# A change to a kernel

A Trainium2 kernel in Tile. Each change is traced through the code before it is run; then its result is given, and at the end why.

## The inputs

From the reference program:

~~~python
D_MODEL = 4096
BATCH = 1
SEQ = 256
DEPTH = 1
DEC_BATCH = 1
DEC_SEQ = 64
PAST_LEN = 128
CHUNK = 64
Q_BLOCK = 128
PLE_DIM = 256
EPS = 1e-6
SB_HEADS = 16
SB_HEAD_DIM = 128
D_SB = SB_HEADS * SB_HEAD_DIM
SSD_HEADS = 32
SSD_HEAD_DIM = 64
D_SSD = SSD_HEADS * SSD_HEAD_DIM
SSD_GROUPS = 8
SSD_STATE = 128
SSD_HPG = SSD_HEADS // SSD_GROUPS
CONV_WIDTH = 4
CONV_CH = D_SSD + 2 * SSD_GROUPS * SSD_STATE
D_MIX = D_SB + D_SSD
N_IN = 4 * D_SB + CONV_CH + D_SSD + SSD_HEADS
_SPLITS = (D_SB, 2 * D_SB, 3 * D_SB, 4 * D_SB, 4 * D_SB + CONV_CH, 4 * D_SB + CONV_CH + D_SSD)
kernel_name = 'hymba_stickbreak_ssd_stream_step'
_drawn_inputs = setup_inputs
def setup_inputs(seed: int = 0) -> dict:
    key = jax.random.key(seed)
    ks = jax.random.split(key, 24)
    f32 = jnp.float32
    nrm = lambda k, shape, s=1.0: jax.random.normal(k, shape, f32) * s
    gain = lambda k, n: 1.0 + 0.01 * jax.random.normal(k, (DEPTH, n), f32)
    dt0 = jnp.exp(jax.random.uniform(ks[13], (DEPTH, SSD_HEADS), f32) * (jnp.log(0.1) - jnp.log(0.001)) + jnp.log(0.001))
    return {
        'x_prompt': nrm(ks[0], (BATCH, SEQ, D_MODEL)),
        'x_sample': nrm(ks[1], (DEC_BATCH, DEC_SEQ, D_MODEL)),
        'cache_k': nrm(ks[2], (DEPTH, DEC_BATCH, PAST_LEN, SB_HEADS, SB_HEAD_DIM)),
        'cache_v': nrm(ks[3], (DEPTH, DEC_BATCH, PAST_LEN, SB_HEADS, SB_HEAD_DIM)),
        'state_conv': nrm(ks[4], (DEPTH, DEC_BATCH, CONV_WIDTH - 1, CONV_CH)),
        'state_ssd': nrm(ks[5], (DEPTH, DEC_BATCH, SSD_HEADS, SSD_HEAD_DIM, SSD_STATE), 0.5),
        'p_prompt': nrm(ks[6], (DEPTH, BATCH, SEQ, PLE_DIM)),
        'p_sample': nrm(ks[7], (DEPTH, DEC_BATCH, DEC_SEQ, PLE_DIM)),
        'norm_pre': gain(ks[8], D_MODEL),
        'norm_post': gain(ks[9], D_MODEL),
        'w_in': nrm(ks[10], (DEPTH, D_MODEL, N_IN), D_MODEL ** -0.5),
        'conv_w': nrm(ks[11], (DEPTH, CONV_WIDTH, CONV_CH), CONV_WIDTH ** -0.5),
        'conv_b': nrm(ks[12], (DEPTH, CONV_CH), 0.01),
        'dt_bias': dt0 + jnp.log(-jnp.expm1(-dt0)),
        'a_log': jnp.log(jax.random.uniform(ks[14], (DEPTH, SSD_HEADS), f32, 1.0, 16.0)),
        'd_skip': gain(ks[15], SSD_HEADS),
        'sb_norm': gain(ks[16], D_SB),
        'ssd_norm': gain(ks[17], D_SSD),
        'w_out': nrm(ks[18], (DEPTH, D_MIX, D_MODEL), D_MIX ** -0.5),
        'w_ple_gate': nrm(ks[19], (DEPTH, D_MODEL, D_MODEL), D_MODEL ** -0.5),
        'w_ple_proj': nrm(ks[20], (DEPTH, PLE_DIM, D_MODEL), PLE_DIM ** -0.5),
        'ple_norm': gain(ks[21], D_MODEL),
    }
def setup_inputs(seed=0):
    import zlib
    import numpy as np
    out = dict(_drawn_inputs(seed))
    spreads = {}
    factors = {'norm_pre': 3.609,
     'norm_post': 119.056,
     'conv_b': 14.35,
     'd_skip': 200.0,
     'sb_norm': 200.0,
     'ssd_norm': 200.0,
     'ple_norm': 200.0,
     'state_ssd': 3.822}
    for name, (base, spread) in spreads.items():
        noise = np.random.default_rng([zlib.crc32(name.encode()), seed]).standard_normal(out[name].shape)
        drawn = base * np.exp(spread * noise) if base else spread * noise
        out[name] = __import__('jax').numpy.asarray(drawn.astype(out[name].dtype))
    for name, factor in factors.items():
        out[name] = (out[name] * factor).astype(out[name].dtype)
    return out
~~~

## The kernel

This version passes the check below. Parts that the changes do not touch are left out, as marked.

~~~python
import math
from contextlib import ExitStack
import concourse.bass as bass
import concourse.tile as tile
from concourse import mybir
from concourse.masks import make_identity
from concourse._compat import with_exitstack
F32 = mybir.dt.float32
F32R = mybir.dt.float32r
AF = mybir.ActivationFunctionType
ALU = mybir.AluOpType
PSUM = bass.MemoryType.PSUM
DRAM = bass.MemoryType.DRAM
P = 128
D = 4096
TP = 256
TS = 64
T = TP + TS
NK = D // P
KG = 4
NG = NK // KG
NCOL = 256
SSDH = 32
EPS = 1e-6
OFF_K, OFF_V, OFF_G = 2048, 4096, 6144
OFF_X, OFF_B, OFF_C, OFF_Z, OFF_DT = 8192, 10240, 11264, 12288, 14336
PLE = 256
WIN = ((0, 128), (128, 256), (192, 320))
XE = 323
XS = 259
WINX = ((0, 128), (128, 256), (195, 323))
MASKED = -(2.0 ** 100)
CLAMP = -87.0
@with_exitstack
def hymba_step(
# ... lines 36 to 38 left out
    w_out, w_ple_gate, w_ple_proj, ple_norm,
    y_prompt, y_sample, k_prompt, v_prompt, conv_prompt, ssd_prompt,
    k_sample, v_sample, conv_sample, ssd_sample,
):
    nc = tc.nc
    V, S, G, PE, SY = nc.vector, nc.scalar, nc.gpsimd, nc.tensor, nc.sync
    const = ctx.enter_context(tc.tile_pool(name="const", bufs=1))
    statp = ctx.enter_context(tc.tile_pool(name="statp", bufs=4))
    actp = ctx.enter_context(tc.tile_pool(name="actp", bufs=NG))
    wp = ctx.enter_context(tc.tile_pool(name="wp", bufs=3))
    ps = ctx.enter_context(tc.tile_pool(name="ps", bufs=4, space=PSUM))
    dram = ctx.enter_context(tc.tile_pool(name="dram", bufs=1, space=DRAM))
    phase = ExitStack()
    const1 = phase.enter_context(tc.tile_pool(name="const1", bufs=1))
    pool = {"wk": phase.enter_context(tc.tile_pool(name="wk1", bufs=1)),
            "ug": phase.enter_context(tc.tile_pool(name="ug1", bufs=4)), "w": 13, "cols": 328}
    S.preload_act_table_set("natural_log_exp_and_others")
    def small(shape=None, dtype=F32):
        return pool["wk"].tile(list(shape or (P, pool["cols"])), dtype, tag="w", name="w", bufs=pool["w"])
    def big(dtype=F32):
        return pool["wk"].tile([P, 512], dtype, tag="b", name="b", bufs=7)
    def nat():
        return pool["wk"].tile([P, 3, P], F32, tag="nat", name="nat", bufs=6)
    def keep(cols=328):
        return pool["wk"].tile([P, cols], F32, tag="keep", name="keep", bufs=8)
    def aux():
        return ps.tile([P, 512], F32, tag="aux", name="aux", bufs=4)
    def group():
        return pool["ug"].tile([P, KG, T], F32, tag="ug", name="ug")
    def stat(shape=(P, T)):
        return statp.tile(list(shape), F32, tag="stat", name="stat")
    ident = const.tile([P, P], F32, name="ident")
    make_identity(nc, ident)
    ones = const.tile([P, P], F32, name="ones")
    V.memset(ones, 1.0)
    ones_r = const1.tile([P, P], F32R, name="ones_r")
    V.tensor_copy(ones_r, ones)
    eps = const.tile([P, 1], F32, name="eps")
    V.memset(eps, EPS)
    tiny = const.tile([P, 1], F32, name="tiny")
    V.memset(tiny, 2.0 ** -62)
    shift = const.tile([P, 1], F32, name="shift")
    V.memset(shift, -62.0 * math.log(2.0))
    gt = const1.tile([P, P], F32, name="gt")
    G.memset(gt, 1.0)
    G.affine_select(out=gt, in_=gt, compare_op=ALU.is_gt, fill=0.0, base=0, pattern=[[-1, P]], channel_multiplier=1)
    stack = const.tile([P, 64], F32, name="stack")
    V.tensor_add(stack, ident[:, 0:64], ident[:, 64:128])
    gt_r = const1.tile([P, P], F32R, name="gt_r")
    V.tensor_copy(gt_r, gt)
    fold = const1.tile([64, 32], F32, name="fold")
    V.tensor_add(fold, ident[0:64, 0:32], ident[0:64, 32:64])
    cap = const1.tile([P, 512], F32, name="cap")
    G.memset(cap, -MASKED)
    for c0, n, base in ((0, 128, 0), (320, 128, 0), (448, 64, 64)):
        G.affine_select(out=cap[:, c0:c0 + n], in_=cap[:, c0:c0 + n], compare_op=ALU.is_gt,
                        fill=MASKED, base=base, pattern=[[1, n]], channel_multiplier=-1)
    G.memset(cap[0:64, 448:512], MASKED)
    le = const1.tile([P, 448], F32, name="le")
    G.memset(le, 1.0)
    for c0, n, base in ((0, 128, 0), (256, 128, 0), (384, 64, 64)):
        G.affine_select(out=le[:, c0:c0 + n], in_=le[:, c0:c0 + n], compare_op=ALU.is_ge,
                        fill=0.0, base=base, pattern=[[1, n]], channel_multiplier=-1)
    G.memset(le[0:64, 384:448], 0.0)
    late = const1.tile([P, 1], F32, name="late")
    G.memset(late, 1.0)
    G.memset(late[0:64, :], 0.0)
    def columns(pool_, parts, name):
        rows = small((P, P))
        r = 0
        for ap in parts:
            n = ap.shape[0]
            SY.dma_start(rows[r:r + n, :], ap)
            r += n
        pt = aux()
        PE.transpose(pt[:, 0:r], rows[0:r, :], ident[0:r, 0:r])
        out = pool_.tile([P, r], F32, name=name)
        V.tensor_copy(out, pt[:, 0:r])
        return out
    def rowsof(ap):
        return ap.rearrange("(t p) -> t p", p=P)
    n_pre = columns(const, [rowsof(norm_pre[0])], "n_pre")
    def weights(src, kg, c0, nk=KG):
        raw = wp.tile([P, nk, NCOL], F32, tag="raw", name="raw", bufs=4)
        SY.dma_start(raw, src[kg * nk * P:(kg + 1) * nk * P, c0:c0 + NCOL].rearrange("(k p) c -> p k c", p=P))
        hi = wp.tile([P, nk, NCOL], F32R, tag="whi", name="whi")
        lo = wp.tile([P, nk, NCOL], F32R, tag="wlo", name="wlo")
        S.copy(hi, raw)
        V.tensor_sub(lo, raw, hi.bitcast(F32))
        return hi, lo
    def three(out, whi, wlo, xhi, xlo, start, stop):
        PE.matmul(out, whi, xhi, start=start, stop=False)
        PE.matmul(out, whi, xlo, start=False, stop=False)
        PE.matmul(out, wlo, xhi, start=False, stop=stop)
    pending = []
    def start(gen, delay=0):
        pending.append([gen, delay])
    def tick():
        for p in list(pending):
            if p[1] > 0:
                p[1] -= 1
                continue
            try:
                p[1] = (next(p[0]) or 1) - 1
            except StopIteration:
                pending.remove(p)
    def drain():
        while pending:
            tick()
    def project(specs, acts, nk=KG, order=range(NG), ticks=True):
        accs = [[ps.tile([P, 512], F32, tag=tag, name="acc", bufs=4)[:, 0:T] for _ in range(2)] for *_, tag in specs]
        ahead = weights(specs[0][0], order[0], specs[0][1], nk)
        for kg in order:
            xhi, xlo = acts(kg)
            for n, ((src, c0, _), acc) in enumerate(zip(specs, accs)):
                if n == 1 and kg != order[-1]:
                    acts(order[order.index(kg) + 1])
                whi, wlo = ahead or weights(src, kg, c0, nk)
                ahead = None
                for f in range(2):
                    for j in range(nk):
                        fs = slice(f * P, (f + 1) * P)
                        three(acc[f], whi[:, j, fs], wlo[:, j, fs], xhi[:, j, :], xlo[:, j, :],
                              kg == order[0] and j == 0, kg == order[-1] and j == nk - 1)
            if ticks:
                tick()
        return accs
    def act_group():
        return (actp.tile([P, KG, T], F32R, tag="ahi", name="ahi"),
                actp.tile([P, KG, T], F32R, tag="alo", name="alo"))
    def rsqrt_mean(out, total, n, shape):
        v, t = stat(shape), stat(shape)
        S.activation(out, total, AF.Ln, scale=1.0 / n, bias=eps)
        V.tensor_scalar(v, total, 1.0 / n, EPS, ALU.mult, ALU.add)
        S.activation(out, out, AF.Exp, scale=-0.5)
        V.tensor_mul(t, out, out)
        V.scalar_tensor_tensor(out=t, in0=t, scalar=-0.5, in1=v, op0=ALU.mult, op1=ALU.mult)
        V.scalar_tensor_tensor(out=out, in0=t, scalar=1.5, in1=out, op0=ALU.add, op1=ALU.mult)
    def factor_of(sqs, n):
        r = stat()
        pt = aux()
        for i, sq in enumerate(sqs):
            PE.matmul(pt[:, 0:T], ones, sq, start=i == 0, stop=i == len(sqs) - 1)
        rsqrt_mean(r, pt[:, 0:T], n, (P, T))
        return r
    def square(sq, t, soon):
        if soon:
            S.activation(sq, t, AF.Square)
        else:
            G.tensor_mul(sq, t, t)
    class Squares:
        def __init__(self, count):
            self.count, self.n, self.sum, self.apart = count, 0, stat(), []
        def add(self, make):
            soon = self.n >= self.count - 2
            if self.n == 0:
                make(self.sum, soon)
            else:
                sq = small()[:, 0:T]
                make(sq, soon)
                if self.n < self.count - 1:
                    G.tensor_add(self.sum, self.sum, sq)
                else:
                    self.apart.append(sq)
            self.n += 1
        def parts(self):
            return [self.sum] + self.apart
    xt_dram = dram.tile([P, NK, T], F32, name="xt_dram")
    u_dram = dram.tile([P, 16, T], F32, name="u_dram")
    m_rows = dram.tile([T, D], F32, name="m_rows")
    t_rows = dram.tile([T, D], F32, name="t_rows")
    ssq = const1.tile([P, 3, NG], F32, name="ssq")
# ... lines 211 to 215 left out
        cs = slice(g * KG * P, (g + 1) * KG * P)
# ... lines 217 to 246 left out
    rx = const1.tile([P, T], F32, name="rx")
    def token_factors():
        rxn, tot = (const1.tile([P, 3], F32, name=n) for n in ("rxn", "tot"))
        V.reduce_sum(tot, ssq, axis=mybir.AxisListType.X)
        rsqrt_mean(rxn, tot, D, (P, 3))
        pt = aux()
        for w, (a, b) in enumerate(((0, 128), (128, 256), (256, 320))):
            n = b - a
            diag = small((P, P))
            V.tensor_scalar_mul(diag[0:n, 0:n], ident[0:n, 0:n], rxn[0:n, w:w + 1])
            PE.matmul(pt[:, a:b], ones[0:n, :], diag[0:n, 0:n], start=True, stop=True)
        V.tensor_copy(rx, pt[:, 0:T])
# ... lines 259 to 265 left out
    def gate_in(g):
        e = small()[:, 0:g.shape[-1]]
        V.tensor_scalar_max(e, g, CLAMP)
        return e
# ... lines 270 to 283 left out
    def silu(g):
        gate_out([gate_in(g)], [g], [g])
    u_groups = [None] * 8
    usq = [Squares(16), None]
    def put_u(i, ap_mul):
        if i % KG == 0:
            u_groups[i // KG] = group()
        if i == 16:
            usq[1] = Squares(16)
        u = u_groups[i // KG][:, i % KG, :]
        ap_mul(u)
        usq[i // 16].add(lambda sq, soon: square(sq, u, soon))
        if i >= 16 and i % KG == KG - 1:
            SY.dma_start(u_dram[:, i - 16 - KG + 1:i - 16 + 1, :], u_groups[i // KG])
    def to_rows(t, h, dst_p, dst_s, n):
        yield 1
        pt = aux()
        for w, (a, b) in enumerate(WIN):
            PE.transpose(pt[:, w * P:(w + 1) * P], t[:, a:b], ident)
        S.copy(n, pt[:, 0:3 * P].rearrange("p (w d) -> p w d", w=3))
        SY.dma_start(dst_p[0, 0].rearrange("(w p) h d -> p w h d", p=P)[:, :, h, :], n[:, 0:2, :])
        SY.dma_start(dst_s[0, 0, :, h, :], n[64:128, 2, :])
    def heads(ip):
        c0 = ip * NCOL
        hs = (ip * 2, ip * 2 + 1)
        qs, kts, vns, gss = [], [], [], []
        if ip == 0:
            q_accs, k_accs, v_accs = qkv0
        else:
            (q_accs,) = project([(w_in[0], c0, "acc")], load_h)
        for acc in q_accs:
            q = small()[:, 0:T]
            V.scalar_tensor_tensor(out=q, in0=acc, scalar=float(P) ** -0.5, in1=rx, op0=ALU.mult, op1=ALU.mult)
            qs.append(q)
        if ip:
            (k_accs,) = project([(w_in[0], OFF_K + c0, "acc")], load_h)
        for i, acc in enumerate(k_accs):
            t = small()[:, 0:T]
            V.tensor_mul(t, acc, rx)
            kts.append(t)
            start(to_rows(t, hs[i], k_prompt, k_sample, nat()), i)
        cks, cvs = [], []
        for h in hs:
            ck, cv = keep(P), keep(P)
            SY.dma_start(ck, cache_k[0, 0, :, h, :])
            SY.dma_start(cv, cache_v[0, 0, :, h, :])
            cks.append(ck)
            cvs.append(cv)
        if ip:
            (v_accs,) = project([(w_in[0], OFF_V + c0, "acc")], load_h)
        for i, acc in enumerate(v_accs):
            t = small()[:, 0:T]
            V.tensor_mul(t, acc, rx)
            vns.append(nat())
            start(to_rows(t, hs[i], v_prompt, v_sample, vns[i]), 2 * i)
            start(stick(hs[i], i, qs[i], kts[i], vns[i], cks[i], cvs[i], gss), 4 * i)
        if ip == 7:
            start(premix())
        for acc in project([(w_in[0], OFF_G + c0, "acc")], load_h)[0]:
            gr = small()[:, 0:T]
            V.tensor_mul(gr, acc, rx)
            silu(gr)
            gss.append(gr)
    def stick(h, i, q, k, vn, ck, cv, gss):
        pt = aux()
        PE.transpose(pt[:, 0:P], ck, ident)
        ckt = keep(P)
        S.copy(ckt, pt[:, 0:P])
        yield 1
        z = aux()
        PE.matmul(z[:, 0:256], k[:, 0:128], q[:, 0:256], start=True, stop=True)
        PE.matmul(z[:, 256:320], ckt, q[:, 256:320], start=True, stop=True)
        PE.matmul(z[:, 320:448], k[:, 128:256], q[:, 128:256], start=True, stop=True)
        PE.matmul(z[:, 448:512], k[:, 192:320], q[:, 256:320], start=True, stop=True)
        zm, l, sp = big(), big(), big()
        V.tensor_tensor(out=zm, in0=z, in1=cap, op=ALU.min)
        S.activation(l, zm, AF.Abs)
        S.activation(l, l, AF.Exp, scale=-1.0)
        S.activation(l, l, AF.Ln, bias=1.0)
        V.scalar_tensor_tensor(out=sp, in0=zm, scalar=0.0, in1=l, op0=ALU.max, op1=ALU.add)
        V.scalar_tensor_tensor(out=zm, in0=zm, scalar=0.0, in1=l, op0=ALU.min, op1=ALU.subtract)
        hi, lo = big(F32R), big(F32R)
        S.copy(hi, sp)
        V.tensor_sub(lo, sp, hi.bitcast(F32))
        yield 2
        later = aux()
        PE.matmul(later, gt_r, hi, start=True, stop=False)
        PE.matmul(later[:, 128:320], ones_r, hi[:, 320:512], start=False, stop=False)
        PE.matmul(later, gt_r, lo, start=False, stop=False)
        PE.matmul(later[:, 128:320], ones_r, lo[:, 320:512], start=False, stop=True)
        V.tensor_sub(zm, zm, later)
        S.activation(sp, zm, AF.Exp)
        yield 1
        while len(gss) <= i:
            yield 1
        o = aux()
        PE.matmul(o[:, 0:256], vn[:, 0, :], sp[:, 0:256], start=True, stop=False)
        PE.matmul(o[:, 128:256], vn[:, 1, :], sp[:, 320:448], start=False, stop=True)
        PE.matmul(o[:, 256:320], cv, sp[:, 256:320], start=True, stop=False)
        PE.matmul(o[:, 256:320], vn[:, 2, :], sp[:, 448:512], start=False, stop=True)
        put_u(h, lambda u: V.tensor_mul(u, o[:, 0:T], gss[i]))
    dt = const1.tile([P, 3, SSDH], F32, name="dt")
    dta = const1.tile([P, 3, SSDH], F32, name="dta")
    dend = const1.tile([P, 3, SSDH], F32, name="dend")
    dtah = const1.tile([P, 3, SSDH], F32R, name="dtah")
    dtal = const1.tile([P, 3, SSDH], F32R, name="dtal")
    bd = const1.tile([P, 16], F32, name="bd")
    dsk = const1.tile([P, 16], F32, name="dsk")
    ctail = const1.tile([P, 6, 32], F32, name="ctail")
    def steps():
        dtb = small((P, SSDH))
        SY.dma_start(dtb, dt_bias[0:1, :].broadcast_to([P, SSDH]))
        al = small((P, SSDH))
        SY.dma_start(al, a_log[0:1, :].broadcast_to([P, SSDH]))
        S.activation(al, al, AF.Exp)
        dpair = d_skip[0].rearrange("(u h) -> h u", h=2)
        for half in range(2):
            SY.dma_start(dsk[half * 64:(half + 1) * 64, :], dpair[half:half + 1, :].broadcast_to([64, 16]))
        dt_acc = aux()[:, 0:T]
        for kg in range(NG):
            part = small((P, KG, SSDH))
            SY.dma_start(part, w_in[0][kg * KG * P:(kg + 1) * KG * P,
                                       OFF_DT:OFF_DT + SSDH].rearrange("(k p) c -> p k c", p=P))
            hl = big(F32R).rearrange("p (k c) -> p k c", k=KG)
            G.memset(hl[:, :, 64:128].bitcast(F32), 0.0)
            S.copy(hl[:, :, 0:32], part)
            V.tensor_sub(hl[:, :, 32:64], part, hl[:, :, 0:32].bitcast(F32))
            yield 1
            for j in range(KG):
                for i, x in enumerate(load_h(kg)):
                    PE.matmul(dt_acc, hl[:, j, :], x[:, j, :], start=kg == j == i == 0,
                              stop=kg == NG - 1 and j == KG - 1 and i == 1)
        both = small()[0:64, 0:T]
        V.tensor_mul(both, dt_acc[0:64, :], rx[0:64, :])
        yield 1
        pt = aux()
        acc = pt[:, 0:3 * SSDH].rearrange("p (w h) -> p w h", w=3)
        for w, (a, b) in enumerate(WIN):
            PE.matmul(acc[:, w, :], both[:, a:b], fold, start=True, stop=True)
        r = small()[:, 0:96]
        r3 = r.rearrange("p (w h) -> p w h", w=3)
        V.tensor_add(r3, acc, dtb.unsqueeze(1).broadcast_to([P, 3, SSDH]))
        e, s, s2, p = (small()[:, 0:96] for _ in range(4))
        S.activation(e, r, AF.Abs)
        S.activation(e, e, AF.Exp, scale=-1.0)
        V.tensor_scalar_add(s, e, 2.0)
        V.reciprocal(s, s)
        V.tensor_mul(s, s, e)
        V.tensor_mul(s2, s, s)
        V.tensor_scalar(p, s2, 2.0 / 17, 2.0 / 15, ALU.mult, ALU.add)
        for d in (13, 11, 9, 7, 5, 3, 1):
            V.tensor_mul(p, p, s2)
            V.tensor_scalar_add(p, p, 2.0 / d)
        V.tensor_mul(p, p, s)
        dt2 = dt.rearrange("p w h -> p (w h)")
        V.scalar_tensor_tensor(out=dt2, in0=r, scalar=0.0, in1=p, op0=ALU.max, op1=ALU.add)
        V.tensor_scalar_mul(dt[:, 2, :], dt[:, 2, :], late)
        for w in range(3):
            V.scalar_tensor_tensor(out=dta[:, w, :], in0=dt[:, w, :], scalar=-1.0, in1=al,
                                   op0=ALU.mult, op1=ALU.mult)
        S.copy(dtah, dta)
        V.tensor_sub(dtal, dta, dtah.bitcast(F32))
        yield 3
        pt = aux()
        acc = pt[:, 0:3 * SSDH].rearrange("p (w h) -> p w h", w=3)
        PE.matmul(acc[:, 0, :], gt, dta[:, 0, :], start=True, stop=False)
        PE.matmul(acc[:, 0, :], ones, dta[:, 1, :], start=False, stop=True)
        PE.matmul(acc[:, 1:3, :], gt, dta[:, 1:3, :], start=True, stop=True)
        S.activation(dend, acc, AF.Exp)
        pt = aux()
        d2 = dta[:, 2, :].rearrange("p (u h) -> p u h", h=2)
        for half in range(2):
            PE.matmul(pt[half * 64:(half + 1) * 64, 0:16], ones[:, 0:64], d2[:, :, half], start=True, stop=True)
        S.activation(bd, pt[:, 0:16], AF.Exp)
    def conv(acc, ct, out):
        ext = small()
        G.memset(ext[:, 0:3], 0.0)
        G.tensor_copy(ext[:, 259:262], vec2[:, 32:128].rearrange("p (j t) -> p j t", t=32)[:, :, ct])
# ... lines 462 to 464 left out
        G.tensor_copy(ctail[:, 3:6, ct], ext[:, 323:326])
        c = small()[:, 0:XE]
        V.tensor_scalar(c, ext[:, 0:XE], vec3[:, ct:ct + 1], cvb[:, ct:ct + 1], ALU.mult, ALU.add)
        for j in range(1, 4):
            V.scalar_tensor_tensor(out=c, in0=ext[:, j:j + XE], scalar=vec3[:, j * 32 + ct:j * 32 + ct + 1],
                                   in1=c, op0=ALU.mult, op1=ALU.add)
        gate_out([gate_in(c)], [c], [out])
    def natural(src):
        pt = aux()
        for w, (a, b) in enumerate(WINX):
            PE.transpose(pt[:, w * P:(w + 1) * P], src[:, a:b], ident)
        return pt[:, 0:3 * P].rearrange("p (w d) -> p w d", w=3)
    def ssd_pair(gp):
        bcs = []
        for off, ct0 in ((OFF_B, 16), (OFF_C, 24)):
            for i, acc in enumerate(project([(w_in[0], off + gp * NCOL, "acc")], load_h)[0]):
                t = keep()
                conv(acc, ct0 + gp * 2 + i, t[:, 0:XE])
                bcs.append(t)
        made = [{}, {}]
        for i in range(2):
            start(group_prep(gp * 2 + i, bcs[i], bcs[2 + i], made[i]), 4 * i)
        for i in range(2):
            ssd_group(gp * 2 + i, made[i])
    def group_prep(g, bt, ct, made):
        h0 = small((P, 2, P))
        SY.dma_start(h0, state_ssd[0, 0].rearrange("(u a) p n -> (a p) u n", a=2)[:, g * 2:g * 2 + 2, :])
        yield 1
        bn = nat()
        S.copy(bn, natural(bt))
        yield 1
        pt = aux()
        for i in range(2):
            PE.transpose(pt[:, i * P:(i + 1) * P], h0[:, i, :], ident)
        h0t = small((P, 2, P))
        S.copy(h0t, pt[:, 0:256].rearrange("p (u n) -> p u n", u=2))
        yield 1
        pt = aux()
        PE.matmul(pt[:, 0:256], bt[:, 0:128], ct[:, 0:256], start=True, stop=True)
        PE.matmul(pt[:, 256:384], bt[:, 128:256], ct[:, 128:256], start=True, stop=True)
        PE.matmul(pt[:, 384:448], bt[:, 195:323], ct[:, XS:XE], start=True, stop=True)
        cb = big()
        V.tensor_mul(cb[:, 0:448], pt[:, 0:448], le)
        G.tensor_copy(cb[:, 448:512], ct[:, XS:XE])
        made.update(h0=h0, h0t=h0t, bn=bn, cb=cb)
    def ssd_group(g, made):
        ys, zs = {}, []
        for i, acc in enumerate(project([(w_in[0], OFF_X + g * NCOL, "acc")], load_h)[0]):
            t = keep()
            conv(acc, g * 2 + i, t[:, 0:XE])
            start(ssd_heads(g * 2 + i, i, t, made, ys), 2 + 2 * i)
        for i, acc in enumerate(project([(w_in[0], OFF_Z + g * NCOL, "acc")], load_h)[0]):
            z = small()[:, 0:T]
            V.tensor_mul(z, acc, rx)
            silu(z)
            zs.append(z)
        start(put_units(g, ys, zs))
    def put_units(g, ys, zs):
        for i in range(2):
            while i not in ys:
                yield 1
            put_u(16 + g * 2 + i, lambda u: V.tensor_mul(u, ys[i], zs[i]))
    def ssd_heads(u, i, xt, made, ys):
        while not made:
            yield 1
        cb, bn, h0, h0t = made["cb"], made["bn"], made["h0"][:, i, :], made["h0t"][:, i, :]
        xn = natural(xt)
        hs = slice(2 * u, 2 * u + 2)
        xdt, xde = nat(), nat()
        for w in range(3):
            def wide(t):
                return t[:, w, hs].unsqueeze(2).broadcast_to([P, 2, 64])
            def split(t):
                return t[:, w, :].rearrange("p (h d) -> p h d", h=2)
            V.tensor_mul(split(xdt), split(xn), wide(dt))
            V.tensor_mul(split(xde), split(xdt), wide(dend))
        wts = []
        for half in range(2):
            h = 2 * u + half
            gh, gl = big(F32R), big(F32R)
            for out, part in ((gh, dtah), (gl, dtal)):
                for c0, c1, w in ((0, 256, 0), (256, 384, 1), (384, 448, 2)):
                    V.tensor_scalar_mul(out[:, c0:c1], le[:, c0:c1], part[:, w, h:h + 1].bitcast(F32))
            yield 1
            if half == 0:
                st = aux()
                PE.matmul(st[:, 0:P], xde[:, 0, :], bn[:, 0, :], start=True, stop=False)
                PE.matmul(st[:, 0:P], xde[:, 1, :], bn[:, 1, :], start=False, stop=True)
                PE.matmul(st[:, P:2 * P], xde[:, 2, :], bn[:, 2, :], start=True, stop=True)
                so = small((P, 2, P))
                S.copy(so[:, 0, :], st[:, 0:P])
                V.scalar_tensor_tensor(out=so[:, 1, :], in0=h0, scalar=bd[:, u:u + 1], in1=st[:, P:2 * P],
                                       op0=ALU.mult, op1=ALU.add)
                for k, dst in enumerate((ssd_prompt, ssd_sample)):
                    SY.dma_start(dst[0, 0].rearrange("(u a) p n -> (a p) u n", a=2)[:, u, :], so[:, k, :])
            df = aux()
            PE.matmul(df[:, 0:448], gt_r, gh[:, 0:448], start=True, stop=False)
            PE.matmul(df[:, 0:448], gt_r, gl[:, 0:448], start=False, stop=False)
            PE.matmul(df[:, 128:256], ones_r, gh[:, 256:384], start=False, stop=False)
            PE.matmul(df[:, 128:256], ones_r, gl[:, 256:384], start=False, stop=True)
            PE.matmul(df[:, 448:512], ones_r, gh[:, 384:448], start=True, stop=False)
            PE.matmul(df[:, 448:512], ones_r, gl[:, 384:448], start=False, stop=True)
            wt = big()
            S.activation(wt, df, AF.Exp)
            V.tensor_mul(wt, wt, cb)
            wts.append(wt)
        yield 1
        y = aux()
        for half, wt in enumerate(wts):
            ph = slice(half * 64, half * 64 + 64)
            PE.matmul(y[ph, 0:256], xdt[:, 0, ph], wt[:, 0:256], start=True, stop=False)
            PE.matmul(y[ph, 128:256], xdt[:, 1, ph], wt[:, 256:384], start=False, stop=True)
            PE.matmul(y[ph, 256:320], xdt[:, 2, ph], wt[:, 384:448], start=True, stop=False)
            PE.matmul(y[ph, 256:320], h0t[:, ph], wt[:, 448:512], start=False, stop=True)
        out = small()[:, 0:T]
        for a, b, xo in ((0, 256, 0), (256, 320, XS)):
            V.scalar_tensor_tensor(out=out[:, a:b], in0=xt[:, xo:xo + b - a], scalar=dsk[:, u:u + 1],
                                   in1=y[:, a:b], op0=ALU.mult, op1=ALU.add)
        ys[i] = out
    factors = {}
    def ssd_factor():
        while usq[1].n < 16:
            yield 1
        yield 4
        factors["ssd"] = factor_of(usq[1].parts(), 2048)
    start(steps())
# ... lines 591 to 594 left out
    def conv_tails():
        yield 1
        for i, dst in enumerate((conv_prompt, conv_sample)):
            pt = aux()
            PE.transpose(pt[0:96, 0:P], ctail[:, 3 * i:3 * i + 3, :].rearrange("p j t -> p (j t)"), ident)
            co = small()[0:96, 0:P]
            S.copy(co, pt[0:96, 0:P])
            SY.dma_start(dst[0, 0].rearrange("j (t p) -> (j t) p", p=P), co)
    start(conv_tails())
    mixed = (4, 5, 6, 7, 0, 1, 2, 3)
    m_parts = {}
    u_rows = {}
    def fetch_u(g):
        if 4 <= g < NG and g not in u_rows:
            u_rows[g] = [nat().rearrange("p w d -> p (w d)")[:, 0:T] for _ in range(KG)]
            for j, u in enumerate(u_rows[g]):
                SY.dma_start(u, u_dram[:, g * KG + j - 16, :])
    def load_mix(g):
        if g in m_parts:
            return m_parts[g]
        if g == 0:
            drain()
# ... lines 617 to 619 left out
        for j in range(KG):
            i = g * KG + j
            if i < 16:
                u, nw, r = u_groups[g][:, j, :], n_sb[:, i:i + 1], factors["sb"]
            else:
                u, nw, r = u_rows[g][j], n_ssd[:, i - 16:i - 15], factors["ssd"]
            V.scalar_tensor_tensor(out=u, in0=u, scalar=nw, in1=r, op0=ALU.mult, op1=ALU.mult)
            S.copy(ahi[:, j, :], u)
            V.tensor_sub(alo[:, j, :], u, ahi[:, j, :].bitcast(F32))
        m_parts[g] = (ahi, alo)
        fetch_u(g + 1)
        return m_parts[g]
    def premix():
        fetch_u(mixed[0])
        yield 4
        for g in mixed[:2]:
            load_mix(g)
            yield 2
    for ip in range(1, 8):
        heads(ip)
    m_joint = project([(w_out[0], 0, "acc"), (w_out[0], NCOL, "acc"), (w_out[0], 2 * NCOL, "aux")], load_mix, order=mixed)
    phase.close()
    pool["wk"] = ctx.enter_context(tc.tile_pool(name="wk2", bufs=1))
    pool["ug"] = ctx.enter_context(tc.tile_pool(name="ug2", bufs=NG))
    pool["w"], pool["cols"] = 10, T
    def two(dtype=F32, bufs=4):
        return pool["wk"].tile([P, 2, T], dtype, tag="two", name="two", bufs=bufs)
    phi, plo = (pool["wk"].tile([P, 2, T], F32R, tag="pl", name="pl", bufs=2) for _ in range(2))
    def load_p():
        pa = two()[:, :, 0:PLE]
        SY.dma_start(pa, p_prompt[0, 0].rearrange("(w p) c -> p w c", p=P))
        pb = two()[0:TS, 0, 0:PLE]
        SY.dma_start(pb, p_sample[0, 0])
        yield 6
        for j in range(2):
            js = slice(j * P, (j + 1) * P)
            pt = aux()
            PE.transpose(pt[:, 0:128], pa[:, 0, js], ident)
            PE.transpose(pt[:, 128:256], pa[:, 1, js], ident)
            PE.transpose(pt[:, 256:320], pb[:, js], ident[0:TS, 0:TS])
            S.copy(phi[:, j, :], pt[:, 0:T])
            V.tensor_sub(plo[:, j, :], pt[:, 0:T], phi[:, j, :].bitcast(F32))
    start(load_p())
    m_groups = []
    msq = Squares(NK)
    def to_token_rows(fp, src, dst):
        t = two()
        for k in range(2):
            V.transpose(out=t[:, k, :], in_=src[:, k, :])
        yield 2
        for k in range(2):
            for a in range(4):
                f0 = fp * NCOL + k * P + 32 * a
                SY.dma_start(dst[:, f0:f0 + 32].rearrange("(b i) j -> i b j", i=32),
                             t[32 * a:32 * a + 32, k, :].rearrange("p (b j) -> p b j", j=32))
    def put_m(f, acc):
        if f % KG == 0:
            m_groups.append(group())
        msq.add(lambda sq, _: S.activation(sq, acc, AF.Square))
        S.activation(m_groups[-1][:, f % KG, :], acc, AF.Copy, scale=n_post[:, f:f + 1])
    for fp in range(16):
        accs = m_joint[fp] if fp < 3 else project([(w_out[0], fp * NCOL, "acc")], load_mix, order=mixed)[0]
        for i, acc in enumerate(accs):
            put_m(fp * 2 + i, acc)
        start(to_token_rows(fp, m_groups[-1][:, fp % 2 * 2:fp % 2 * 2 + 2, :], m_rows), 1)
    embedded = []
    def embed():
        fp = len(embedded)
        (accs,) = project([(w_ple_proj[0], fp * NCOL, "aux")], lambda kg: (phi, plo), nk=2, order=(0,), ticks=False)
        e = pool["wk"].tile([P, 2, T], F32, tag="e", name="e", bufs=5)
        for i, acc in enumerate(accs):
            S.copy(e[:, i, :], acc)
        embedded.append([e[:, 0, :], e[:, 1, :]])
    embed()
    r_m = factor_of(msq.parts(), D)
# ... lines 695 to 697 left out
    def load_x2(g):
        if g < len(x_parts):
            return x_parts[g]
        ahi, alo = act_group()
        mg = m_groups[g]
        for j in range(KG):
            if j % 2 == 0:
                xt = two()
                SY.dma_start(xt, xt_dram[:, g * KG + j:g * KG + j + 2, :])
            m = mg[:, j, :]
            V.tensor_mul(m, m, r_m)
            (G if j % 2 else V).tensor_add(m, m, xt[:, j % 2, :])
            S.copy(ahi[:, j, :], m)
            V.tensor_sub(alo[:, j, :], m, ahi[:, j, :].bitcast(F32))
        x_parts.append((ahi, alo))
        return x_parts[g]
    gsq = Squares(NK)
    def put_pair(fp, gates, es):
        t = two()
        gate_out(gates, es, gates)
        for i, s in enumerate(gates):
            gsq.add(lambda sq, soon: square(sq, s, soon))
        for i, s in enumerate(gates):
            S.activation(t[:, i, :], s, AF.Copy, scale=n_ple[:, fp * 2 + i:fp * 2 + i + 1])
        start(to_token_rows(fp, t, t_rows), 1)
    joint = project([(w_ple_gate[0], 0, "acc"), (w_ple_gate[0], NCOL, "acc"), (w_ple_gate[0], 2 * NCOL, "aux")], load_x2)
    base, late_rows = [], []
    def load_rows(t, prompt, sample, g, ws=(0, 1, 2), to=None):
        cs = slice(g * 512, (g + 1) * 512)
        for w in ws:
            c0, n = w * 512 if to is None else to, 256 if w == 2 else 512
            SY.dma_start(t[:, c0:c0 + n], sample[:, cs].rearrange("t (u c) -> u t c", u=2) if w == 2
                         else prompt[w * P:(w + 1) * P, cs])
    def add_scaled(out, w, rows, factors):
        c0, n = w * 512, 256 if w == 2 else 512
        V.scalar_tensor_tensor(out=out[:, c0:c0 + n], in0=rows[:, 0:n], scalar=factors[:, w:w + 1],
                               in1=out[:, c0:c0 + n], op0=ALU.mult, op1=ALU.add)
    def rows_tile(make):
        return make.rearrange("p k t -> p (k t)")
    def make_base():
        r_tok = const.tile([P, 3], F32, name="r_tok")
        for w in range(3):
            n = 64 if w == 2 else P
            d = small((P, n))
            V.tensor_mul(d, r_m[:, w * P:w * P + n], stack if w == 2 else ident)
            V.reduce_sum(r_tok[:, w:w + 1], d, axis=mybir.AxisListType.X)
        yield 1
        for g in range(NG):
            t = rows_tile(group())
            load_rows(t, x_prompt[0], x_sample[0], g)
            for w in range(3):
                mt = rows_tile(two())
                load_rows(mt, m_rows[0:TP], m_rows[TP:T], g, (w,), 0)
                yield 2
                add_scaled(t, w, mt, r_tok)
            base.append(t)
    def fetch_rows():
        yield 4
        for g in range(NG - 1):
            late_rows.append(rows_tile(actp.tile([P, KG, T], F32, tag=("ahi", "alo")[g % 2], name="rows")))
            load_rows(late_rows[-1], t_rows[0:TP], t_rows[TP:T], g)
            if g % 2:
                yield 1
    def put_joint():
        for fp in range(3):
            put_pair(fp, joint[fp], embedded[fp])
            yield 1
            embed()
            yield 1
    joint = [[gate_in(acc) for acc in accs] for accs in joint]
    start(put_joint())
    start(make_base(), 2)
    for fp in range(3, 16):
        if fp == 15:
            start(fetch_rows(), 1)
        (accs,) = project([(w_ple_gate[0], fp * NCOL, "acc")], load_x2)
        put_pair(fp, [gate_in(acc) for acc in accs], embedded[fp])
        if fp + 5 < 16:
            embed()
    drain()
    late_rows.append(rows_tile(actp.tile([P, KG, T], F32, tag="alo", name="rows")))
    load_rows(late_rows[-1], t_rows[0:TP], t_rows[TP:T], NG - 1)
    r_g = const.tile([P, 3], F32, name="r_g")
    total, last = gsq.parts()
    pt = aux()
    for w, (a, b) in enumerate(((0, 128), (128, 256), (256, 320))):
        for half in range(2 if w == 2 else 1):
            rows = pt[half * 64:half * 64 + b - a, w:w + 1]
            PE.matmul(rows, total[:, a:b], ones[:, 0:1], start=True, stop=False)
            PE.matmul(rows, last[:, a:b], ones[:, 0:1], start=False, stop=True)
    rsqrt_mean(r_g, pt[:, 0:3], D, (P, 3))
    for g, (t, y) in enumerate(zip(late_rows, base)):
        cs = slice(g * 512, (g + 1) * 512)
        for w in range(3):
            add_scaled(y, w, t[:, w * 512:], r_g)
        SY.dma_start(y_prompt[0][:, cs].rearrange("(w p) c -> p w c", p=P),
                     y[:, 0:1024].rearrange("p (w c) -> p w c", w=2))
        S.dma_start(y_sample[0][:, cs].rearrange("t (u c) -> u t c", u=2), y[:, 1024:1280])
_INS = ['x_prompt', 'x_sample', 'cache_k', 'cache_v', 'state_conv', 'state_ssd', 'p_prompt', 'p_sample',
        'norm_pre', 'norm_post', 'w_in', 'conv_w', 'conv_b', 'dt_bias', 'a_log', 'd_skip', 'sb_norm', 'ssd_norm',
        'w_out', 'w_ple_gate', 'w_ple_proj', 'ple_norm']
_OUTS = [((1, 256, 4096), 'float32'), ((1, 64, 4096), 'float32'),
         ((1, 1, 256, 16, 128), 'float32'), ((1, 1, 256, 16, 128), 'float32'),
         ((1, 1, 3, 4096), 'float32'), ((1, 1, 32, 64, 128), 'float32'),
         ((1, 1, 64, 16, 128), 'float32'), ((1, 1, 64, 16, 128), 'float32'),
         ((1, 1, 3, 4096), 'float32'), ((1, 1, 32, 64, 128), 'float32')]
def kernel(**inputs):
# ... lines 805 to 808 left out
    from concourse.bass_utils import run_bass_kernel_spmd as _run
    nc = _bacc.Bacc("TRN2", target_bir_lowering=False, num_devices=1)
    arrays, args = {}, []
    for name in _INS:
        a = _np.ascontiguousarray(inputs[name])
        arrays[f"in_{name}_dram"] = a
        args.append(nc.dram_tensor(f"in_{name}_dram", a.shape, _mybir.dt.from_np(a.dtype), kind="ExternalInput").ap())
    for i, (shape, dtype) in enumerate(_OUTS):
        dt = _mybir.dt.from_np(_np.dtype(dtype))
        args.append(nc.dram_tensor(f"out_{i}_dram", shape, dt, kind="ExternalOutput").ap())
    with _tile.TileContext(nc) as tc:
        hymba_step(tc, *args)
    r = _run(nc, [arrays], core_ids=[0])
    return tuple(r.results[0][f"out_{i}_dram"] for i in range(len(_OUTS)))
~~~

## The check

Each version is built for the chip and then run in the instruction-level simulator with its race detector on. The run must end, and the outputs must be finite and agree with the reference within bounds. A version can fail by a data race, a semaphore race, a deadlock, NaN or inf, wrong values, a read of memory that it has not written, or a refusal by the build. The simulator fills memory that was never written with NaN and refuses most reads of bytes that still belong to an earlier tile. Tile gives a tile its slot at its first write; tiles of one tag take their slots in the order in which the code first writes them, while other ready work may be reordered; a deadlock over slots is found when the kernel is built.

## Change 1, to the kernel above

~~~diff
--- before.py
+++ after.py
@@ -56,7 +56,7 @@
     def small(shape=None, dtype=F32):
         return pool["wk"].tile(list(shape or (P, pool["cols"])), dtype, tag="w", name="w", bufs=pool["w"])
     def big(dtype=F32):
-        return pool["wk"].tile([P, 512], dtype, tag="b", name="b", bufs=7)
+        return pool["wk"].tile([P, 512], dtype, tag="b", name="b", bufs=6)
     def nat():
         return pool["wk"].tile([P, 3, P], F32, tag="nat", name="nat", bufs=6)
     def keep(cols=328):
@@ -385,8 +385,8 @@
     dt = const1.tile([P, 3, SSDH], F32, name="dt")
     dta = const1.tile([P, 3, SSDH], F32, name="dta")
     dend = const1.tile([P, 3, SSDH], F32, name="dend")
-    dtah = const1.tile([P, 3, SSDH], F32R, name="dtah")
-    dtal = const1.tile([P, 3, SSDH], F32R, name="dtal")
+    off = const1.tile([P, SSDH, 16], F32, name="off")
+    sums_dram = dram.tile([SSDH, 512], F32, name="sums_dram")
     bd = const1.tile([P, 16], F32, name="bd")
     dsk = const1.tile([P, 16], F32, name="dsk")
     ctail = const1.tile([P, 6, 32], F32, name="ctail")
@@ -441,9 +441,42 @@
         for w in range(3):
             V.scalar_tensor_tensor(out=dta[:, w, :], in0=dt[:, w, :], scalar=-1.0, in1=al,
                                    op0=ALU.mult, op1=ALU.mult)
-        S.copy(dtah, dta)
-        V.tensor_sub(dtal, dta, dtah.bitcast(F32))
-        yield 3
+        tri = small((P, P))
+        V.tensor_copy(tri, le[:, 0:P])
+        for c in range(1, 4):
+            G.memset(tri[0:32 * c, 32 * c:32 * c + 32], 0.0)
+        yield 1
+        pt = aux()
+        PE.matmul(pt[0:32, 0:128], dta[:, 0, :], tri, start=True, stop=True)
+        PE.matmul(pt[0:32, 128:256], dta[:, 1, :], tri, start=True, stop=True)
+        PE.matmul(pt[0:32, 256:320], dta[:, 2, :], tri[:, 64:128], start=True, stop=True)
+        sums = big()
+        S.copy(sums[0:32, 0:256], pt[0:32, 0:256])
+        V.tensor_copy(sums[0:32, 256:448], pt[0:32, 128:320])
+        V.tensor_copy(sums[0:32, 448:512], pt[0:32, 256:320])
+        SY.dma_start(sums_dram, sums[0:32, :])
+        pt = aux()
+        acc = pt.rearrange("p (k h) -> p k h", k=16)
+        after = small((P, P))
+        V.tensor_scalar_mul(after, gt, -1.0)
+        for c in range(4):
+            mat = small((P, P))
+            V.tensor_copy(mat, le[:, 0:P])
+            if c:
+                V.tensor_copy(mat[0:32 * c, :], after[0:32 * c, :])
+            early = small((P, P))
+            G.memset(early, 0.0)
+            if c:
+                G.memset(early[0:32 * c, :], -1.0)
+            yield 1
+            PE.matmul(acc[:, c, :], mat, dta[:, 0, :], start=True, stop=True)
+            PE.matmul(acc[:, 8 + c, :], mat, dta[:, 1, :], start=True, stop=True)
+            if c >= 2:
+                PE.matmul(acc[:, 10 + c, :], mat, dta[:, 2, :], start=True, stop=True)
+                PE.matmul(acc[:, 12 + c, :], early, dta[:, 2, :], start=True, stop=True)
+            PE.matmul(acc[:, 4 + c, :], after, dta[:, 0, :], start=True, stop=False)
+            PE.matmul(acc[:, 4 + c, :], early, dta[:, 1, :], start=False, stop=True)
+        V.tensor_copy(off, acc.rearrange("p k h -> p h k"))
         pt = aux()
         acc = pt[:, 0:3 * SSDH].rearrange("p (w h) -> p w h", w=3)
         PE.matmul(acc[:, 0, :], gt, dta[:, 0, :], start=True, stop=False)
@@ -538,44 +571,37 @@
                 return t[:, w, :].rearrange("p (h d) -> p h d", h=2)
             V.tensor_mul(split(xdt), split(xn), wide(dt))
             V.tensor_mul(split(xde), split(xdt), wide(dend))
-        wts = []
+        sums = []
         for half in range(2):
-            h = 2 * u + half
-            gh, gl = big(F32R), big(F32R)
-            for out, part in ((gh, dtah), (gl, dtal)):
-                for c0, c1, w in ((0, 256, 0), (256, 384, 1), (384, 448, 2)):
-                    V.tensor_scalar_mul(out[:, c0:c1], le[:, c0:c1], part[:, w, h:h + 1].bitcast(F32))
-            yield 1
-            if half == 0:
-                st = aux()
-                PE.matmul(st[:, 0:P], xde[:, 0, :], bn[:, 0, :], start=True, stop=False)
-                PE.matmul(st[:, 0:P], xde[:, 1, :], bn[:, 1, :], start=False, stop=True)
-                PE.matmul(st[:, P:2 * P], xde[:, 2, :], bn[:, 2, :], start=True, stop=True)
-                so = small((P, 2, P))
-                S.copy(so[:, 0, :], st[:, 0:P])
-                V.scalar_tensor_tensor(out=so[:, 1, :], in0=h0, scalar=bd[:, u:u + 1], in1=st[:, P:2 * P],
-                                       op0=ALU.mult, op1=ALU.add)
-                for k, dst in enumerate((ssd_prompt, ssd_sample)):
-                    SY.dma_start(dst[0, 0].rearrange("(u a) p n -> (a p) u n", a=2)[:, u, :], so[:, k, :])
-            df = aux()
-            PE.matmul(df[:, 0:448], gt_r, gh[:, 0:448], start=True, stop=False)
-            PE.matmul(df[:, 0:448], gt_r, gl[:, 0:448], start=False, stop=False)
-            PE.matmul(df[:, 128:256], ones_r, gh[:, 256:384], start=False, stop=False)
-            PE.matmul(df[:, 128:256], ones_r, gl[:, 256:384], start=False, stop=True)
-            PE.matmul(df[:, 448:512], ones_r, gh[:, 384:448], start=True, stop=False)
-            PE.matmul(df[:, 448:512], ones_r, gl[:, 384:448], start=False, stop=True)
-            wt = big()
-            S.activation(wt, df, AF.Exp)
-            V.tensor_mul(wt, wt, cb)
-            wts.append(wt)
+            t = big()
+            SY.dma_start(t, sums_dram[2 * u + half:2 * u + half + 1, :].broadcast_to([P, 512]))
+            sums.append(t)
+        yield 1
+        st = aux()
+        PE.matmul(st[:, 0:P], xde[:, 0, :], bn[:, 0, :], start=True, stop=False)
+        PE.matmul(st[:, 0:P], xde[:, 1, :], bn[:, 1, :], start=False, stop=True)
+        PE.matmul(st[:, P:2 * P], xde[:, 2, :], bn[:, 2, :], start=True, stop=True)
+        so = small((P, 2, P))
+        S.copy(so[:, 0, :], st[:, 0:P])
+        V.scalar_tensor_tensor(out=so[:, 1, :], in0=h0, scalar=bd[:, u:u + 1], in1=st[:, P:2 * P],
+                               op0=ALU.mult, op1=ALU.add)
+        for k, dst in enumerate((ssd_prompt, ssd_sample)):
+            SY.dma_start(dst[0, 0].rearrange("(u a) p n -> (a p) u n", a=2)[:, u, :], so[:, k, :])
+        for half, t in enumerate(sums):
+            t16 = t.rearrange("p (k c) -> p k c", k=16)
+            V.tensor_sub(t16, t16, off[:, 2 * u + half, :].unsqueeze(2).broadcast_to([P, 16, 32]))
+            V.tensor_scalar_min(t, t, 0.0)
+            S.activation(t, t, AF.Exp)
+            V.tensor_mul(t, t, cb)
         yield 1
         y = aux()
-        for half, wt in enumerate(wts):
-            ph = slice(half * 64, half * 64 + 64)
-            PE.matmul(y[ph, 0:256], xdt[:, 0, ph], wt[:, 0:256], start=True, stop=False)
-            PE.matmul(y[ph, 128:256], xdt[:, 1, ph], wt[:, 256:384], start=False, stop=True)
-            PE.matmul(y[ph, 256:320], xdt[:, 2, ph], wt[:, 384:448], start=True, stop=False)
-            PE.matmul(y[ph, 256:320], h0t[:, ph], wt[:, 448:512], start=False, stop=True)
+        pieces = ((0, 256, 0, 0, True, False), (128, 256, 256, 1, False, True),
+                  (256, 320, 384, 2, True, False), (256, 320, 448, 3, False, True))
+        for a, b, c, w, first_, last_ in pieces:
+            for half, wt in enumerate(sums):
+                ph = slice(half * 64, half * 64 + 64)
+                PE.matmul(y[ph, a:b], h0t[:, ph] if w == 3 else xdt[:, w, ph], wt[:, c:c + b - a],
+                          start=first_, stop=last_)
         out = small()[:, 0:T]
         for a, b, xo in ((0, 256, 0), (256, 320, XS)):
             V.scalar_tensor_tensor(out=out[:, a:b], in0=xt[:, xo:xo + b - a], scalar=dsk[:, u:u + 1],
@@ -637,6 +663,16 @@
             yield 2
     for ip in range(1, 8):
         heads(ip)
+    def to_token_rows(fp, src, dst):
+        t = two()
+        for k in range(2):
+            V.transpose(out=t[:, k, :], in_=src[:, k, :])
+        yield 2
+        for k in range(2):
+            for a in range(4):
+                f0 = fp * NCOL + k * P + 32 * a
+                SY.dma_start(dst[:, f0:f0 + 32].rearrange("(b i) j -> i b j", i=32),
+                             t[32 * a:32 * a + 32, k, :].rearrange("p (b j) -> p b j", j=32))
     m_joint = project([(w_out[0], 0, "acc"), (w_out[0], NCOL, "acc"), (w_out[0], 2 * NCOL, "aux")], load_mix, order=mixed)
     phase.close()
     pool["wk"] = ctx.enter_context(tc.tile_pool(name="wk2", bufs=1))
@@ -644,6 +680,7 @@
     pool["w"], pool["cols"] = 10, T
     def two(dtype=F32, bufs=4):
         return pool["wk"].tile([P, 2, T], dtype, tag="two", name="two", bufs=bufs)
+        start(to_token_rows(fp, m_groups[-1][:, fp % 2 * 2:fp % 2 * 2 + 2, :], m_rows), 1)
     phi, plo = (pool["wk"].tile([P, 2, T], F32R, tag="pl", name="pl", bufs=2) for _ in range(2))
     def load_p():
         pa = two()[:, :, 0:PLE]
@@ -662,16 +699,6 @@
     start(load_p())
     m_groups = []
     msq = Squares(NK)
-    def to_token_rows(fp, src, dst):
-        t = two()
-        for k in range(2):
-            V.transpose(out=t[:, k, :], in_=src[:, k, :])
-        yield 2
-        for k in range(2):
-            for a in range(4):
-                f0 = fp * NCOL + k * P + 32 * a
-                SY.dma_start(dst[:, f0:f0 + 32].rearrange("(b i) j -> i b j", i=32),
-                             t[32 * a:32 * a + 32, k, :].rearrange("p (b j) -> p b j", j=32))
     def put_m(f, acc):
         if f % KG == 0:
             m_groups.append(group())
@@ -681,7 +708,6 @@
         accs = m_joint[fp] if fp < 3 else project([(w_out[0], fp * NCOL, "acc")], load_mix, order=mixed)[0]
         for i, acc in enumerate(accs):
             put_m(fp * 2 + i, acc)
-        start(to_token_rows(fp, m_groups[-1][:, fp % 2 * 2:fp % 2 * 2 + 2, :], m_rows), 1)
     embedded = []
     def embed():
         fp = len(embedded)
@@ -726,8 +752,11 @@
         cs = slice(g * 512, (g + 1) * 512)
         for w in ws:
             c0, n = w * 512 if to is None else to, 256 if w == 2 else 512
-            SY.dma_start(t[:, c0:c0 + n], sample[:, cs].rearrange("t (u c) -> u t c", u=2) if w == 2
-                         else prompt[w * P:(w + 1) * P, cs])
+            if w < 2:
+                SY.dma_start(t[:, c0:c0 + n], prompt[w * P:(w + 1) * P, cs])
+                continue
+            for u in range(2):
+                SY.dma_start(t[u * TS:(u + 1) * TS, c0:c0 + n], sample[:, g * 512 + u * n:g * 512 + (u + 1) * n])
     def add_scaled(out, w, rows, factors):
         c0, n = w * 512, 256 if w == 2 else 512
         V.scalar_tensor_tensor(out=out[:, c0:c0 + n], in0=rows[:, 0:n], scalar=factors[:, w:w + 1],
@@ -792,7 +821,9 @@
             add_scaled(y, w, t[:, w * 512:], r_g)
         SY.dma_start(y_prompt[0][:, cs].rearrange("(w p) c -> p w c", p=P),
                      y[:, 0:1024].rearrange("p (w c) -> p w c", w=2))
-        S.dma_start(y_sample[0][:, cs].rearrange("t (u c) -> u t c", u=2), y[:, 1024:1280])
+        for u in range(2):
+            S.dma_start(y_sample[0][:, g * 512 + u * NCOL:g * 512 + (u + 1) * NCOL],
+                        y[u * TS:(u + 1) * TS, 1024:1280])
 _INS = ['x_prompt', 'x_sample', 'cache_k', 'cache_v', 'state_conv', 'state_ssd', 'p_prompt', 'p_sample',
         'norm_pre', 'norm_post', 'w_in', 'conv_w', 'conv_b', 'dt_bias', 'a_log', 'd_skip', 'sb_norm', 'ssd_norm',
         'w_out', 'w_ple_gate', 'w_ple_proj', 'ple_norm']
~~~

### Trace

1. The diff in order.
 - `big()`: tag `b` goes from 7 slots to 6.
 - `dtah`, `dtal` are removed; `off` [128, 32, 16] in const1 and the DRAM tile `sums_dram` [32, 512] are new.
 - `steps()`: `tri`, `after`, `mat`, `early` (tag `w`), one `big` for `sums`, two `aux` banks.
 - `ssd_heads`: the `gh`/`gl` matmuls give way to a broadcast DMA of `sums_dram`, a subtraction of `off`, a min with 0, an Exp and a product with `cb`; the `y` matmuls are reordered by piece.
 - `to_token_rows` is defined earlier, before `m_joint`.
 - Inside `two()`, a `start(to_token_rows(...))` line is added after `return`.
 - The old `to_token_rows` definition and the `start(...)` in the `fp` loop after `put_m` are removed.
 - `load_rows` and the last `y_sample` store split the sample part into two DMAs.

2. Slots of tag `b`. Could 6 slots lock up? One `stick` writes `zm, l, sp, hi, lo`, five slots. `zm, l, hi, lo` end before the `while len(gss) <= i` wait, so only `sp` stays. A second stick then makes 1 + 5 = 6. In the SSD part, `cb` of two groups plus two `sums` for each of two heads is 2 + 4 = 6. The next head's pair waits for the first pair, whose last readers are `y` matmuls that need no new `b` tile. No cycle appears in the printed lines. Lines 591 to 594, which are left out, probably order some of these starts, so this is not a full proof.

3. Space. Tag `b` loses 512 * 4 = 2048 bytes. `off` adds 32 * 16 * 4 = 2048 and the two removed tiles gave 2 * 96 * 4 = 768. The net is 768 bytes less, so space does not grow.

4. Is the block sum right? `tri` is `le[:, 0:128]` (1 where k <= t) with rows below 32c zeroed in columns 32c to 32c+31, for c = 1, 2, 3. So `sums[h, t]` adds `dta` from the start of t's block of 32 up to t. Columns 0:256 are windows 0 and 1. Columns 256:448 copy `pt` 128:320, which is window 1 and the 64 sample tokens, and 448:512 repeat the sample. The sample uses `tri[:, 64:128]` with `dta[:, 2]`, whose rows 0:64 were zeroed through `late`. All 512 columns on 32 rows are written before the DMA.

5. Is `off` right? For c = 2, `mat` is 1 where k <= s on rows 64 up, and -1 where k > s on rows 0:64. The wanted exponent for t in block 2 is the block sum plus the terms k > s before row 64, minus the terms from 64 to s; that is `sums - off`. Blocks 4 to 7 (s in window 0, t in window 1) take `-gt` on window 0 and -1 on the earlier rows of window 1, which matches. Blocks 8 to 11 repeat the first form for window 1. For c = 2, 3 the indices `10 + c` = 12, 13 and `12 + c` = 14, 15 fill the sample and the old-state blocks. All sixteen are written. For s > t the value is positive; the min gives 0, Exp gives 1, and the `le` mask in `cb` zeroes it. Values agree.

6. PSUM bits in `acc`. Each `start=True` clears its bank's bits. The only two-matmul sums are `acc[:, 4 + c, :]`, and they are adjacent: nothing with `start=True` falls between them. The Trainium skill's PSUM page says only bits are cleared and data stays, so finished blocks survive. Closed.

7. The `y` reorder. Halves 0 and 1 write partitions 0:64 and 64:128. The same page states that the zero region is per bank and the written quadrants, so half 1's `start` leaves half 0's bits alone. Per half the order is 0:256 start, 128:256 add, 256:320 start, 256:320 add, as before.

8. Operands. `mat[0:32 * c, :]` starts at partition 0 and reads `after` at partition 0. GpSimd writes only SBUF. `t16` and `off[:, h, :]` broadcast to [128, 16, 32] match in shape. The broadcast read of `sums_dram` has `sums_dram` written in `steps()`, and DRAM tile dependencies are tracked like those of `u_dram`. Nothing illegal is seen.

9. Split DMAs. In `load_rows`, w = 2 has n = 256, so u = 0 covers rows 0:64 with sample columns g*512 to g*512+256, and u = 1 covers rows 64:128 with the next 256. This equals the old `(u c)` layout. The `y_sample` store is the same with `NCOL` = 256.

10. The moved definition. `to_token_rows` calls `two()`, which is bound after it. The body is a generator and runs only when ticked, after `two` exists. `put_pair` still starts it for `t_rows`, so `t_rows` is filled.

11. Who starts it for `m_rows`? The loop `for fp in range(16):` now has only `put_m(fp * 2 + i, acc)` in its inner loop and no start. The only line naming `m_rows` as destination is now in `two()`:
 `return pool["wk"].tile([P, 2, T], dtype, tag="two", ...)` and, below it at the same indent, `start(to_token_rows(fp, m_groups[-1]..., m_rows), 1)`.
 Could it run? It follows an unconditional `return`, so no call of `two()` reaches it. Trip fp = 0 queues nothing, nor does fp = 8, nor fp = 15. Of 16 * 8 = 128 DMAs into `m_rows`, none is issued.

12. Is `m_rows` written elsewhere? `m_rows = dram.tile([T, D], ...)` only makes it. The omitted lines 211 to 215, 217 to 246, 259 to 265 and 695 to 697 are unchanged, and the former version had the loop's start as the visible filler of all 4096 columns. No other writer is visible.

13. Who reads it? `make_base` is started with `start(make_base(), 2)` and, for each g, does `load_rows(mt, m_rows[0:TP], m_rows[TP:T], g, (w,), 0)`. For g = 0, w = 0 it copies `m_rows[0:128, 0:512]` into `mt`, all never written. `add_scaled(t, w, mt, r_tok)` then multiplies it by `r_tok` and adds it into `base`, which goes to `y_prompt` and `y_sample`. Every schedule has this read. The following `drain()` makes certain the generator finishes.

14. Weighing. The SSD rewrite holds in values and bits; slot pressure on tag `b` is an unproven small risk. The read of `m_rows` with no writer is certain and is met at the first `m_rows` load. The memory would be NaN fill, so NaN in `mt` and the outputs is the alternative label, and a refusal at build of a tile with no first write is another. The forecast is a read of memory that was never written.

Verdict before the run: it reads memory that it has not written, or goes out of bounds (chance of passing: 2 in 100).

### Result

The version produced NaN or inf.

~~~text
NonfiniteError: m_rows_135 has 65536 nan elements, 100%
~~~

## Trying a fix

Steps 11 to 13 found it. The 65536 NaN elements of `m_rows_135` are one 128 by 512 read, the size of `m_rows[0:128, 0:512]`, unwritten because `start(to_token_rows(...))` follows `return` in `two()`. The repair must queue it once per `fp`, after both `put_m` calls.

~~~diff
--- before.py
+++ after.py
@@ -681,5 +681,4 @@
     def two(dtype=F32, bufs=4):
         return pool["wk"].tile([P, 2, T], dtype, tag="two", name="two", bufs=bufs)
-        start(to_token_rows(fp, m_groups[-1][:, fp % 2 * 2:fp % 2 * 2 + 2, :], m_rows), 1)
     phi, plo = (pool["wk"].tile([P, 2, T], F32R, tag="pl", name="pl", bufs=2) for _ in range(2))
     def load_p():
@@ -709,4 +708,5 @@
         for i, acc in enumerate(accs):
             put_m(fp * 2 + i, acc)
+        start(to_token_rows(fp, m_groups[-1][:, fp % 2 * 2:fp % 2 * 2 + 2, :], m_rows), 1)
     embedded = []
     def embed():
~~~

Sixteen generators with eight DMAs each fill all 4096 columns of `m_rows` for all 320 tokens before `make_base` loads them. The four slots of tag `two` and their order return to those of the passing kernel, and no tile is added. The remaining risk is a wrong value from the new `sums_dram` and `off` arithmetic, which the NaN could have hidden. The recount of its sixteen blocks agrees with the old sums, so a pass is likely. Chance of passing: 94 in 100.

The patched version passed the check.

The pass confirms that `m_rows` is filled before `make_base` uses it, and that the block sums, `off` and the split DMAs give values within bounds; the patched version was not run on a chip. The patch cures the fault by supplying the data. It adds no wait beyond the passing kernel's, keeps the SSD rewrite and gives up only the dead line. The early definition of `to_token_rows` stays and does no harm.

## Why change 1 failed

The deciding rule is the simulator's NaN fill of memory that was never written, given with the check; that no writer is left comes from the code. Before the change, the `start` in the `fp` loop protected these reads. A chip would be harmed too: by the code, `add_scaled` adds whatever the DRAM holds into `y_prompt` and `y_sample` (not run).

The trace in hindsight. The trace reached the cause, and the failure is the NaN that step 14 listed as an alternative label; its forecast, a read of memory that was never written, names the same fault but not the reported result. Step 11 decided it, and step 13 gave the first piece that is read. Step 12 rested partly on left-out lines, and step 2 left slot pressure open because of them. The patched version keeps the six `b` slots, the block sums, the reordered `y` matmuls and the split DMAs, so its pass settles those doubts for the build and the simulator; for a chip they are not run. The runs showed no second fault.

To carry over. When a change moves a helper or the line that starts its generator, check that the start is still reachable, not below a `return`, and that each DRAM tile read later still has a writer.
